# A change to a kernel

A Trainium2 kernel in raw Bass. Each change is traced through the code before it is run; then its result is given, and at the end why.

## The inputs

From the reference program:

~~~python
D_MODEL = 1024
BATCH = 1
SEQ = 512
DEPTH = 1
PLE_DIM = 256
NSA_HEADS = 8
NSA_KV_GROUPS = 2
NSA_REP = NSA_HEADS // NSA_KV_GROUPS
NSA_HEAD_DIM = 64
NSA_WIDTH = NSA_HEADS * NSA_HEAD_DIM
CMP_BLOCK = 32
CMP_STRIDE = 16
SEL_BLOCK = 64
N_SEL = 16
WINDOW = 512
SEL_Q_CHUNK = 16
MLA_HEADS = 8
Q_LORA = 256
KV_LORA = 128
QK_NOPE = 64
QK_ROPE = 32
V_DIM = 64
MLA_WIDTH = MLA_HEADS * V_DIM
ROPE_THETA = 10000.0
MAX_POS_OFFSET = 4096
D_FF = 2816
CONV_WIDTH = 3
Q_BLOCK = 128
EPS = 1e-6
NEG = -1e30
BIG = 1e9
IN_SIZES = (NSA_WIDTH, 6 * NSA_KV_GROUPS * NSA_HEAD_DIM, 3 * NSA_HEADS, Q_LORA, KV_LORA, QK_ROPE, 2 * D_MODEL)
N_IN = NSA_WIDTH + 6 * NSA_KV_GROUPS * NSA_HEAD_DIM + 3 * NSA_HEADS + Q_LORA + KV_LORA + QK_ROPE + 2 * D_MODEL
DEPTH_2 = 2
CHUNK = 64
N_A = DEPTH_2 // 2
N_B = DEPTH_2 - N_A
HGRN_EXPAND = 128
HGRN_HEADS = D_MODEL // 128
HGRN_FDIM = HGRN_HEADS * HGRN_EXPAND
HGRN_VDIM = D_MODEL // HGRN_HEADS
DIFF_HEADS = D_MODEL // 128
REL_BUCKETS = 32
def setup_inputs(seed=0):
    out = dict(first_inputs(seed))
    for name, value in second_inputs(seed + 1).items():
        if name != "x":
            out[name + "_2"] = value
    return out
def setup_inputs(seed=0):
    import zlib
    import numpy as np
    out = dict(_drawn_inputs(seed))
    spreads = {}
    factors = {'nsa_pos_k': 7.295,
     'nsa_ck_b1': 23.104,
     'nsa_cv_b1': 3.869,
     'mla_g_q': 3.298,
     'b_conv': 3.005,
     'b_norm_pre_2': 5.26,
     'b_norm_post_2': 2.934,
     'b_subln_2': 3.035}
    for name, (base, spread) in spreads.items():
        noise = np.random.default_rng([zlib.crc32(name.encode()), seed]).standard_normal(out[name].shape)
        drawn = base * np.exp(spread * noise) if base else spread * noise
        out[name] = jnp.asarray(drawn.astype(out[name].dtype))
    for name, factor in factors.items():
        out[name] = (out[name] * factor).astype(out[name].dtype)
    return out
~~~

## The kernel

This version passes the check below. Parts that the changes do not touch are left out, as marked.

~~~python
import math
from contextlib import ExitStack
import numpy as np
# ... lines 4 to 9 stand in the diff
ACT = mybir.ActivationFunctionType
AX_X = mybir.AxisListType.X
P = 128
T, D = 512, 1024
TT = T // P
KD = D // P
# ... lines 16 to 19 left out
CMP_L, CMP_S = 32, 16
# ... lines 21 to 24 left out
QK = NOPE + ROPE
O_KV = NH * DH
O_TOK = O_KV + 6 * G2 * DH
NTOK = 3 * NH + QL + KVL + ROPE
O_MERGE = O_TOK + NTOK
FF = 2816
NFF = FF // P
PLE = 256
THETA = 10000.0
HH = D // P
FF2 = 4 * D
NFF2 = FF2 // P
LEVELS = (1, 2, 4, 8, 16, 32, 64)
HW2 = T // 2
# ... lines 39 to 44 stand in the diff
TRI = 1280
STOP = None
def rel_segments():
    half = BUCKETS // 2
# ... lines 49 to 65 left out
    slots = []
# ... lines 67 to 102 left out
    for half in range(2):
# ... lines 104 to 132 left out
GROUPS = [("q", 4, "act"), ("kv01", 2, "act"), ("kv24", 2, "act"), ("kv35", 4, "vec"), ("tok", 8, "vec"),
# ... lines 134 to 136 left out
def group_table():
    at, by, out = 0, {"act": 0, "vec": 0, "conv": 0}, {}
    for name, n, reader in GROUPS:
        out[name] = (at, reader, by[reader])
        at += n
# ... lines 142 to 149 stand in the diff
    return u if u < U_DIFF else J_DIFF + (u - U_DIFF) // 2
def program(nc, t, out):
    with ExitStack() as ctx:
        ctx.enter_context(nc.allow_non_contiguous_dma(reason="a few hundred biases and positions, once"))
        def sb(name, shape, dt=F32):
            return ctx.enter_context(nc.sbuf_tensor(name, shape, dt))
        def sem(name):
# ... lines 157 to 167 stand in the diff
        small = sb("small", [P, 256])
        negh = sb("negh", [P, 8])
        lvmask = sb("lvmask", [P, len(LEVELS), HW2], U8)
        idmask = sb("idmask", [P, T], U8)
        def big(a, n):
            return BIG[:, a:a + n]
# ... lines 174 to 182 left out
        tok = big(14624, TT * NTOK).rearrange("p (t c) -> p t c", t=TT)
# ... lines 184 to 194 left out
        uT = BIG[:, :].rearrange("p (f t) -> p f t", t=T)
# ... lines 196 to 199 left out
        hQ, hF, hK = (big(4096 * i, 4096).rearrange("p (h t) -> p h t", h=HH) for i in range(3))
# ... lines 201 to 206 left out
        qp, ks = PB[:, 3584:4096], PB[:, 4096:4608]
        kst = PB[:, 4608:4608 + 384].rearrange("p (c k) -> p c k", c=3)
# ... lines 209 to 215 stand in the diff
        rbt = PB[0:2 * HH, 4480:4480 + BUCKETS]
        lamt = PB[:, 4608:4864].rearrange("p (a d) -> p a d", a=4)
        stage = PB[:, 0:5 * P].rearrange("p (a c) -> p a c", a=5)
# ... lines 219 to 225 stand in the diff
        pmin, psum_, prec = (small[:, a:a + 12].rearrange("p (b q) -> p b q", b=3) for a in (40, 52, 64))
        oss, orr = (small[:, a:a + 8].rearrange("p (b q) -> p b q", b=2) for a in (76, 84))
# ... lines 228 to 239 left out
        C_GAIN = {"mix": 0, "ffn": 8, "hgrn": 16, "mlp0": 24, "kv": 32, "dq": 40, "mlp1": 48}
        C_GQ, C_GKV, C_BCONV = 56, 58, 59
        NROW = 2 * FF // P
        C_CONV = C_BCONV + NROW
        CUT = 3 * NROW // 2
# ... lines 245 to 251 left out
        ring_full = [sem(f"ring_full{i}") for i in range(RING)]
        ring_used = sem("ring_used")
        consts = sem("consts")
        pool_chain, vec_chain, act_chain = sem("pool_chain"), sem("vec_chain"), sem("act_chain")
        cols_psum, cols_ready = sem("cols_psum"), sem("cols_ready")
        ss_ready, rstd_ready, xn_ready = sem("ss_ready"), sem("rstd_ready"), sem("xn_ready")
        tp_full, ht_act, ht_vec = sem("tp_full"), sem("ht_act"), sem("ht_vec")
# ... lines 259 to 264 stand in the diff
        trig_arg, trig_ready, gates_ready = sem("trig_arg"), sem("trig_ready"), sem("gates_ready")
        hid_psum, hid_ready, kvc_psum, kvc_ready = (sem(s) for s in ("hid_psum", "hid_ready", "kvc_psum", "kvc_ready"))
        cs_psum, cs_shift, cs_exp, cs_prob, pc_psum, pc_ready = (sem(s) for s in (
            "cs_psum", "cs_shift", "cs_exp", "cs_prob", "pc_psum", "pc_ready"))
        s_full, p_biased, p_exp, p_scaled = (sem(s) for s in ("s_full", "p_biased", "p_exp", "p_scaled"))
        pt_psum, pt_act, pt_vec, pv_done, o_evac = (sem(s) for s in ("pt_psum", "pt_act", "pt_vec", "pv_done", "o_evac"))
        mq_psum, mq_copied, mk_copied, mtok_done = (sem(s) for s in ("mq_psum", "mq_copied", "mk_copied", "mtok_done"))
        mt_psum, mt_evac = sem("mt_psum"), sem("mt_evac")
        conv_act, conv_vec, gelu_ready, u_ready = (sem(s) for s in ("conv_act", "conv_vec", "gelu_ready", "u_ready"))
        ps_free["conv"] = conv_vec
        pt_in_psum, ple_pt, gate_psum, gate_ready, eg_ready = (sem(s) for s in (
            "pt_in_psum", "ple_pt", "gate_psum", "gate_ready", "eg_ready"))
        relu_ready = sem("relu_ready")
        lv_ready, lv_psum, lv_masked, hs_ready = (sem(s) for s in ("lv_ready", "lv_psum", "lv_masked", "hs_ready"))
        kst_psum, kst_ready, kvs_psum, state_ready = (sem(s) for s in ("kst_psum", "kst_ready", "kvs_psum", "state_ready"))
        ho_psum, ho_ss, ho_r, on_ready, ot_psum, ot_evac = (sem(s) for s in (
            "ho_psum", "ho_ss", "ho_r", "on_ready", "ot_psum", "ot_evac"))
        rel_out, rel_in, hgz = sem("rel_out"), sem("rel_in"), sem("hgz")
        vec_lam, act_lam, merged = sem("vec_lam"), sem("act_lam"), sem("merged")
# ... lines 284 to 293 stand in the diff
            def __call__(self, ins):
# ... lines 295 to 298 left out
        def stop_at(name):
# ... lines 300 to 317 stand in the diff
            elif name == "nsa_ck_w1":
                n_used += 1
# ... lines 320 to 322 left out
            elif name in ("w_uq", "w_ukv"):
                slot_free.append((mq_psum, TT))
            elif name == "ple":
# ... lines 326 to 342 stand in the diff
            sp.wait_ge(stored, 16)
        @block.gpsimd
        def _(pool):
# ... lines 346 to 484 left out
            norm(5)
# ... lines 486 to 491 stand in the diff
            resid(5)
            if stop_at("diff"):
# ... lines 494 to 497 left out
        def _(act):
# ... lines 499 to 508 left out
            for j in range(3):
                for lo, hi in ((j * NROW, min((j + 1) * NROW, CUT)), (max(j * NROW, CUT), (j + 1) * NROW)):
                    if lo >= hi:
                        continue
                    part, r0 = (1, lo) if lo < CUT else (2, lo - CUT)
                    src = t["w_conv"][0][j].rearrange("(r c) -> r c", c=P)[lo - j * NROW:hi - j * NROW, :]
                    act.dma_start(stage[r0:r0 + hi - lo, part, :], src).then_inc(rows_in, 16)
            for j, name in enumerate(("nsa_pos_k", "nsa_pos_v")):
                for g2 in range(G2):
# ... lines 518 to 523 stand in the diff
                kind = NORMS[n]
                if kind != "raw":
                    k = n if n < 2 else n - 1
                    for tt in range(TT):
# ... lines 528 to 533 left out
                        a.activation(XN[:, tt, :], X[:, tt, :], ACT.Square, scale=float(D) ** -0.5,
# ... lines 535 to 554 stand in the diff
                    act.wait_ge(*((eg_ready, 2 * (tt + 1)) if r == 2 else (y_full, 4 * r + tt + 1)))
# ... lines 556 to 593 left out
            def head_out(base, h):
# ... lines 595 to 601 left out
                for tt in range(TT):
                    if i or tt:
                        act.wait_ge(ho_ss, 4 * i + tt)
                    a.activation(junk[:, :], bank[6][:, tt * P:(tt + 1) * P],
                                 ACT.Square, scale=float(P) ** -0.5,
# ... lines 607 to 613 stand in the diff
            for i, dst in enumerate((kcT, vcT)):
                evac("kv01", i, dst).then_inc(ps_free["act"], 1)
            for i, dst in enumerate((ksT, kwT)):
                evac("kv24", i, dst).then_inc(ps_free["act"], 1)
# ... lines 618 to 620 left out
            a.activation(gates[:, :, :], tok[:, :, 0:3 * NH], ACT.Sigmoid).then_inc(gates_ready, 1)
# ... lines 622 to 670 left out
            for j in range(NFF):
                if j >= 2:
                    act.wait_ge(u_ready, j - 1)
                for s in range(2):
                    f = s * NFF + j
                    wait_group("up", 2 * j + s)
# ... lines 677 to 684 stand in the diff
            norm(2)
# ... lines 686 to 691 stand in the diff
                    a.activation(gate[:, tt, h * HALF:(h + 1) * HALF], bank[2 * tt + h][:, :],
                                 ACT.Sigmoid).then_inc(gate_ready, 1)
            resid(2)
            if stop_at("ple"):
                return
# ... lines 697 to 708 stand in the diff
                    act.wait_ge(kvs_psum, h)
# ... lines 710 to 715 stand in the diff
            def mlp(name, l):
                base = NFF2 * l
                for f in range(NFF2):
                    n = base + f
                    if n >= 2:
# ... lines 721 to 734 stand in the diff
            exp(U_DIFF)
            exp(U_DIFF + 1)
            for h in range(HH + 2):
# ... lines 738 to 743 left out
                if 1 <= h <= HH:
# ... lines 745 to 750 stand in the diff
            norm(6)
            mlp("up1", 1)
            resid(6)
        @block.vector
        def _(vec):
            chain = Chain(vec, vec_chain)
            v = nc.vector
            def norm(n):
                kind = NORMS[n]
                if kind != "raw":
                    k = n if n < 2 else n - 1
                    for tt in range(TT):
# ... lines 763 to 781 stand in the diff
                    vec.wait_ge(yr_ready, 4 * r + tt + 1)
                    for h in range(2):
# ... lines 784 to 786 left out
                        src = gate[:, tt, h * HALF:(h + 1) * HALF] if r == 2 else bank[2 * tt + h][:, :]
# ... lines 788 to 838 left out
                v.tensor_copy(vsw[:, tt, :, :].rearrange("p j c -> p (j c)"), b[:, 0:256]).then_inc(ps_free["vec"], 1)
# ... lines 840 to 843 left out
                v.tensor_copy(tok[:, tt, 256 * s:256 * s + n], b[:, 0:n]).then_inc(ps_free["vec"], 1)
# ... lines 845 to 962 left out
                    v.tensor_tensor(mergedT[:, f, :], b[:, :], gm[:, f, :], ALU.mult).then_inc(ps_free["vec"], 1)
                else:
                    tmp = mtmp2[:, f % 2, :]
                    v.tensor_tensor(tmp, b[:, :], gm[:, KD + f, :], ALU.mult).then_inc(ps_free["vec"], 1)
# ... lines 967 to 973 left out
            for j in range(NFF):
                for s in range(2):
# ... lines 976 to 979 left out
                    for tap, sh in ((1, 1), (0, 2)):
                        ins = v.scalar_tensor_tensor(out=y[:, sh:T], in0=b[:, 0:T - sh], scalar=tapcol(tap, f),
                                                     in1=y[:, sh:T], op0=ALU.mult, op1=ALU.add)
                        if tap:
                            chain(ins)
# ... lines 985 to 997 stand in the diff
                    sl = gate[:, tt, h * HALF:(h + 1) * HALF]
                    v.tensor_tensor(sl, bank[2 * tt + h][:, :], sl, ALU.mult).then_inc(eg_ready, 1)
            resid(2)
# ... lines 1001 to 1010 stand in the diff
                i = base + h
                on = on_d if base else on_h
# ... lines 1013 to 1026 left out
            for h in range(HH):
# ... lines 1028 to 1072 left out
                v.tensor_tensor(ks, hK[:, h, :], sfx, ALU.mult).then_inc(hs_ready, 1)
# ... lines 1074 to 1076 left out
                for c in range(1, 3):
                    vec.wait_ge(state_ready, 3 * h + c)
                    v.scalar_tensor_tensor(out=state[:, c, :], in0=state[:, c - 1, :],
# ... lines 1080 to 1085 stand in the diff
            def mlp(name, l):
                for f in range(NFF2):
                    n = NFF2 * l + f
# ... lines 1089 to 1102 stand in the diff
            for m in range(2 * HH):
                chain(v.memset(bias_master(m)[0:DH, T - DH:T], MASKED))
# ... lines 1105 to 1107 left out
            for h in range(HH + 1):
# ... lines 1109 to 1126 left out
                    turned(J_DIFF + h)
                if h + 1 < HH:
# ... lines 1129 to 1134 stand in the diff
            norm(6)
            mlp("up1", 1)
            resid(6)
        @block.tensor
        def _(pe):
# ... lines 1140 to 1147 stand in the diff
                    pe.wait_ge(ps_free[GT[name][1]], GT[name][2] + i - 3)
                elif i == 0:
                    for e in ("act", "vec"):
                        before = sum(c for nm, c, r in GROUPS if r == e and GT[nm][0] < n)
# ... lines 1152 to 1160 stand in the diff
                else:
# ... lines 1162 to 1174 stand in the diff
                        s = slot(name, i // 2)
                        w = s.rearrange("p (k c) -> p k c", k=KD)
                    b = group(name, i)
                    for k in range(KD):
                        lhs = w[:, k, (i % 2) * P:(i % 2 + 1) * P] if weights is None else weights(s, i, k)
                        ins = m.matmul(b[:, :], lhs, x[:, k, :], start=(k == 0), stop=(k == KD - 1))
                    ins.then_inc(ps_full, 1)
            def token_major(name, i, cols, x, si):
                s = slot(name, si)[:, 0:KD * cols].rearrange("p (k c) -> p k c", k=KD)
                for tt in range(TT):
                    b = group(name, i + tt)
                    for k in range(KD):
# ... lines 1187 to 1192 stand in the diff
                    for j in range(2):
                        k = 2 * i + j
                        for tt in range(TT):
                            for h in range(2):
                                ins = m.matmul(bank[2 * tt + h][:, :], x[:, k, tt * P:(tt + 1) * P],
                                               s[:, j * D + h * HALF:j * D + (h + 1) * HALF],
                                               start=(k == 0), stop=(k == nk - 1))
                            if k == nk - 1:
                                ins.then_inc(s_last, 1)
                    if i < nk // 2 - 1:
                        ins.then_inc(ring_used, 1)
# ... lines 1204 to 1369 left out
            for i in range(16):
# ... lines 1371 to 1379 left out
                ins.then_inc(ps_full, 1)
            pe.wait_ge(merged, KD)
            rows_out("w_o", KD, mergedT, y_full)
# ... lines 1383 to 1398 stand in the diff
            pe.wait_ge(p_in, 16)
            for k in range(2):
                for tt in range(TT):
# ... lines 1402 to 1408 stand in the diff
                for h in range(2):
# ... lines 1410 to 1412 left out
                ins.then_inc(y_full, 1)
            if stop_at("ple"):
                return
            def head_turn(base, h):
                pe.wait_ge(on_ready, base + h + 1)
                if base + h:
                    pe.wait_ge(ot_evac, base + h)
                for tt in range(TT):
# ... lines 1421 to 1432 stand in the diff
            for h in range(HH):
# ... lines 1434 to 1463 left out
                for c in range(TT):
# ... lines 1465 to 1467 left out
                    if c:
                        pe.wait_ge(state_ready, 3 * h + c)
                        ins = m.matmul(dst, qp[:, c * P:(c + 1) * P], state[:, c - 1, :], start=False, stop=True)
# ... lines 1471 to 1491 stand in the diff
                h, mm = divmod(i, 2)
# ... lines 1493 to 1496 left out
            for h in range(HH + 2):
# ... lines 1498 to 1512 left out
                    ins.then_inc(pv_done, 1)
# ... lines 1514 to 1520 stand in the diff
def build(nc, names, tensors, out):
# ... lines 1522 to 1528 left out
def kernel(**inputs):
# ... lines 1530 to 1533 left out
    for name in _INS:
        a = np.ascontiguousarray(inputs[name])
        arrays[f"in_{name}_dram"] = a
        args.append(nc.dram_tensor(f"in_{name}_dram", a.shape, mybir.dt.from_np(a.dtype), kind="ExternalInput").ap())
# ... lines 1538 to 1541 left out
~~~

## The check

Each version is built for the chip and then run in the instruction-level simulator with its race detector on. The run must end, and the outputs must be finite and agree with the reference within bounds. A version can fail by a data race, a semaphore race, a deadlock, NaN or inf, wrong values, a read of memory that it has not written, or a refusal by the build. The simulator fills memory that was never written with NaN and refuses most reads of bytes that still belong to an earlier tile.

## Change 1, to the kernel above

~~~diff
--- before.py
+++ after.py
@@ -4,6 +4,7 @@
 import concourse.bass as bass
 from concourse import mybir
 F32 = mybir.dt.float32
+F32R = mybir.dt.float32r
 I32 = mybir.dt.int32
 U8 = mybir.dt.uint8
 ALU = mybir.AluOpType
@@ -39,6 +40,7 @@
 BUCKETS, MAXDIST = 32, 128
 LAM_INIT = 0.8 - 0.6 * math.exp(-0.3 * 1)
 RING, SLOT = 5, 2048
+RAW, HL = 2, 3
 HALF = D // 2
 QOFF = {3: 0, 2: 512, 0: 896, 1: 1024}
 QORDER = (3, 2, 0, 1)
@@ -142,8 +144,11 @@
         by[reader] += n
     return out
 GT = group_table()
+NEXT = (None, "up", "ple_gate", "hq", "up0", "dk", "up1")
 NORMS = ("mix", "ffn", "raw", "hgrn", "mlp0", "kvq", "mlp1")
+ROWS = {"w_o": KD, "down": NFF, "ple_gate": KD, "h_out": KD, "down0": NFF2, "d_out": KD, "down1": NFF2}
 UNITS_NSA, UNITS_MLA, UNITS_DIFF = 2 * NH, MH, 2 * HH
+TOKEN_MAJOR = ("hi", "hg", "dv")
 J_MLA, J_DIFF = UNITS_NSA, UNITS_NSA + UNITS_MLA
 U_DIFF = J_DIFF
 def job_of(u):
@@ -157,11 +162,21 @@
             return ctx.enter_context(nc.semaphore(name))
         bank = [ctx.enter_context(nc.psum_tensor(f"bank{i}", [P, 512], F32)) for i in range(8)]
         X = sb("X", [P, TT, D])
-        HT = sb("HT", [P, KD, T])
-        ring = sb("ring", [P, RING, SLOT])
         BIG = sb("BIG", [P, 8 * 2048])
-        GM = sb("GM", [P, 8192])
-        PB = sb("PB", [P, 5 * TRI])
+        with ExitStack() as first:
+            def sb1(name, shape):
+                return first.enter_context(nc.sbuf_tensor(name, shape, F32))
+            HT = sb1("HT", [P, KD, T])
+            GM = sb1("GM", [P, 8192])
+            PB = sb1("PB", [P, 5 * TRI])
+            ring = sb1("ring", [P, RING, SLOT])
+        HXh = sb("HXh", [P, KD, T], F32R)
+        HX2h = sb("HX2h", [P, KD, T], F32R)
+        HXl = sb("HXl", [P, KD, T], F32R)
+        HX2l = sb("HX2l", [P, KD, T], F32R)
+        sb("pb_rest", [P, 5 * TRI - KD * T])
+        raw = sb("raw", [P, RAW, SLOT])
+        WHL = sb("WHL", [P, HL, 2, D], F32R)
         GB = sb("GB", [P, D])
         ident = sb("ident", [P, P])
         cols = sb("cols", [P, 300])
@@ -209,7 +224,6 @@
         state = PB[:, 4992:4992 + 384].rearrange("p (c k) -> p c k", c=3)
         dK, dQ = (big(4096 * i, 4096).rearrange("p (h t) -> p h t", h=HH) for i in range(2))
         dV = big(8192, 4096).rearrange("p (t d) -> p t d", t=TT)
-        HT2 = GM[:, 0:4096].rearrange("p (k t) -> p k t", k=KD)
         on_h, on_d = (x.rearrange("p (b t c) -> p b t c", b=2, t=TT) for x in (PB[:, 5376:6400], GM[:, 0:1024]))
         subg = sb("subg", [P, 2, P])
         vec16 = PB[0:2 * HH, 3 * TRI:3 * TRI + 640]
@@ -219,7 +233,7 @@
         junk = sb("junk", [P, P])
         rel_dram = nc.dram_tensor("rel_dram", [2 * HH, P, 641], F32)
         def bias_master(m):
-            return GM[:, 4096 + 512 * m:4608 + 512 * m] if m < 8 else big(12288 + 512 * (m - 8), 512)
+            return GM[:, 512 * m:512 * (m + 1)] if m >= 8 else big(12288 + 512 * m, 512)
         ss, rstd = small[:, 0:4], small[:, 4:8]
         yss, yms, yr = small[:, 8:16], small[:, 16:20], small[:, 20:24]
         mss, mr = small[:, 24:32], small[:, 32:40]
@@ -259,6 +273,8 @@
         y_full, yss_ready, yr_ready = sem("y_full"), sem("yss_ready"), sem("yr_ready")
         t_full, x_ready, gain_in = sem("t_full"), sem("x_ready"), sem("gain_in")
         ps_full = sem("ps_full")
+        w_hi, w_lo, x_hi, x_lo = sem("w_hi"), sem("w_lo"), sem("x_hi"), sem("x_lo")
+        dq_hi, dq_lo = sem("dq_hi"), sem("dq_lo")
         ps_free = {"act": sem("ps_free_act"), "vec": sem("ps_free_vec")}
         mss_ready, mr_ready, mtok_ready = sem("mss_ready"), sem("mr_ready"), sem("mtok_ready")
         mct_psum, mct_ready = sem("mct_psum"), sem("mct_ready")
@@ -284,10 +300,23 @@
         stored = sem("stored")
         slots = weight_slots(t)
         slot_at = {(name, i): n for n, (name, i, _) in enumerate(slots)}
-        full_after, added = [], [0] * RING
+        n0 = slot_at["up", 0]
+        def place(n):
+            return n % RING if n < n0 else (n - n0) % RAW
+        full_after, added, before, held = [], [0] * RING, [], {}
         for n, (_, _, parts) in enumerate(slots):
-            added[n % RING] += 16 * len(parts)
-            full_after.append(added[n % RING])
+            added[place(n)] += 16 * len(parts)
+            full_after.append(added[place(n)])
+            before.append(held.get(place(n)))
+            held[place(n)] = n
+            if n == n0 - 1:
+                under = [held[RAW + i] for i in range(HL)]
+        units, unit_at = [], {}
+        for n, (name, i, _) in enumerate(slots):
+            if n >= n0 and name != "ple":
+                for j in range(2):
+                    unit_at[name, 2 * i + j] = len(units)
+                    units.append((n, j))
         class Chain:
             def __init__(self, eng, s):
                 self.eng, self.s, self.n = eng, s, 0
@@ -300,18 +329,30 @@
             return STOP == name
         def ycount(r, tt):
             return 8 * r + 2 * tt - (tt if r == 2 else 4 if r > 2 else 0)
-        slot_free, n_used = [], 0
+        slot_free, unit_free, n_used = [], [], 0
         outs = {"w_o": (y_full, 4), "down": (y_full, 8), "ple_gate": (gate_psum, 4), "h_out": (y_full, 16),
                 "down0": (y_full, 20), "d_out": (y_full, 24), "down1": (y_full, 28)}
         for n, (name, i, _) in enumerate(slots):
             g0 = GT[name][0] if name in GT else None
-            if name in outs:
+            if n >= n0 and name != "ple":
+                for j in range(2):
+                    if name in outs and 2 * i + j == ROWS[name] - 1:
+                        unit_free.append(outs[name])
+                    elif name in outs or name in TOKEN_MAJOR and j == 0:
+                        n_used += 1
+                        unit_free.append((ring_used, n_used))
+                    elif name in TOKEN_MAJOR:
+                        unit_free.append((ps_full, g0 + 4 * (i + 1)))
+                    else:
+                        unit_free.append((ps_full, g0 + 2 * i + j + 1))
+                slot_free.append((w_lo, len(unit_free)))
+            elif name in outs:
                 if n + 1 < len(slots) and slots[n + 1][0] == name:
                     n_used += 1
                     slot_free.append((ring_used, n_used))
                 else:
                     slot_free.append(outs[name])
-            elif name in ("kv35", "tok", "hi", "hg", "dv"):
+            elif name in ("kv35", "tok"):
                 slot_free.append((ps_full, g0 + 4 * (i + 1)))
             elif name in ("br_nsa", "br_mla"):
                 slot_free.append((ps_full, GT["br"][0] + 8 * i + (8 if name == "br_mla" else 4)))
@@ -326,17 +367,32 @@
                 slot_free.append((y_full, 12))
             else:
                 slot_free.append((ps_full, g0 + 2 * (i + 1)))
+        last = len(slots)
+        last = last if STOP is None else slot_at[{"mix": "up", "ffn": "ple_gate", "ple": "hq", "hgrn": "up0", "diff": "up1"}[STOP], 0]
+        n_units = sum(1 for n, _ in units if n < last)
+        def raw_unit(w):
+            n, j = units[w]
+            s = raw[:, place(n), :]
+            if slots[n][0] in ROWS or slots[n][0] in TOKEN_MAJOR:
+                return s[:, j * D:(j + 1) * D], lambda part: WHL[:, w % HL, part, :]
+            return s.rearrange("p (k a c) -> p k a c", k=KD, a=2)[:, :, j, :], \
+                lambda part: WHL[:, w % HL, part, :].rearrange("p (k c) -> p k c", k=KD)
+        def ht0(n):
+            return 8 * n - 4
+        x0, nx = {}, 0
+        for name in ("down", "h_out", "down0", "d_out", "down1"):
+            x0[name] = nx
+            nx += ROWS[name]
         block = ctx.enter_context(nc.Block())
         @block.sync
         def _(sp):
             sp.dma_start(X[:, :, :], t["x"][0].rearrange("(t p) d -> p t d", p=P)).then_inc(x_in, 16)
-            last = len(slots) if STOP is None else slot_at[{"mix": "up", "ffn": "ple_gate", "ple": "hq", "hgrn": "up0", "diff": "up1"}[STOP], 0]
             for n, (name, i, parts) in enumerate(slots[:last]):
-                if n >= RING:
-                    sp.wait_ge(*slot_free[n - RING])
-                s = ring[:, n % RING, :]
+                if before[n] is not None:
+                    sp.wait_ge(*slot_free[before[n]])
+                s = ring[:, place(n), :] if n < n0 else raw[:, place(n), :]
                 for view, src in parts:
-                    sp.dma_start(view(s), src).then_inc(ring_full[n % RING], 16)
+                    sp.dma_start(view(s), src).then_inc(ring_full[place(n)], 16)
             nres = 7 if STOP is None else {"mix": 1, "ffn": 2, "ple": 3, "hgrn": 4, "diff": 6}[STOP]
             sp.wait_ge(x_ready, 4 * nres)
             sp.dma_start(out[0].rearrange("(t p) d -> p t d", p=P), X[:, :, :]).then_inc(stored, 16)
@@ -486,6 +542,8 @@
             pool.wait_ge(rel_out, 16)
             pool.wait_ge(tp_full, 8 * 6)
             for m in range(2 * HH):
+                if m == HH:
+                    pool.wait_ge(ps_full, GT["dv"][0] + 16)
                 src = bass.AP(rel_dram, m * P * 641 + P - 1, [[640, P], [1, T]])
                 pool.dma_start(bias_master(m), src).then_inc(rel_in, 16)
             head_stats(HH, HH)
@@ -518,6 +576,31 @@
                     act.dma_start(stage[0:CMP_L, 3 + j, g2 * DH:(g2 + 1) * DH], t[name][0]).then_inc(rows_in, 16)
             def copy(dst, src, **k):
                 return a.activation(dst, src, ACT.Copy, **k)
+            done = [0]
+            def split(w):
+                while done[0] <= min(w, n_units - 1):
+                    u = done[0]
+                    act.wait_ge(ring_full[place(units[u][0])], full_after[units[u][0]])
+                    act.wait_ge(*(unit_free[u - HL] if u >= HL else slot_free[under[u]]))
+                    src, dst = raw_unit(u)
+                    copy(dst(0), src).then_inc(w_hi, 1)
+                    done[0] += 1
+            def rows_split(name, x, ready):
+                nk, w = ROWS[name], unit_at[name, 0]
+                def high(k):
+                    act.wait_ge(*ready(k))
+                    if k >= KD:
+                        act.wait_ge(*unit_free[w + k - KD])
+                    copy(HXh[:, k % KD, :], x[:, k, :]).then_inc(x_hi, 1)
+                for k in range(4):
+                    high(k)
+                    if k == 1:
+                        split(w + 2)
+                for k in range(nk):
+                    if k + 4 < nk:
+                        high(k + 4)
+                    if k < nk - 1:
+                        split(w + k + HL)
             def wait_group(name, i):
                 act.wait_ge(ps_full, GT[name][0] + i + 1)
             def norm(n):
@@ -535,20 +618,24 @@
                                      accum_out=ss[:, tt:tt + 1]).then_inc(ss_ready, 1)
                 if n == 0:
                     act.wait_ge(cols_ready, 1)
-                for kt in range(0, KD, 2):
+                    for kt in range(0, KD, 2):
+                        act.wait_ge(tp_full, kt + 1)
+                        c = C_GAIN[kind] + kt
+                        copy(HT[:, kt, :], bank[4 + kt % 4][:, :], scale=cols[:, c:c + 1]).then_inc(ht_act, 1)
+                    return
+                split(unit_at[NEXT[n], 0] + 1)
+                for kt in range(KD):
                     act.wait_ge(tp_full, 8 * n + kt + 1)
                     src = bank[4 + kt % 4][:, :]
                     if kind == "raw":
-                        copy(HT[:, kt, :], src).then_inc(ht_act, 1)
-                    elif kind == "kvq":
-                        copy(HT[:, kt, :], src, scale=cols[:, C_GAIN["kv"] + kt:C_GAIN["kv"] + kt + 1]) \
-                            .then_inc(act_chain, 1)
-                        chain.n += 1
-                        copy(HT2[:, kt, :], src, scale=cols[:, C_GAIN["dq"] + kt:C_GAIN["dq"] + kt + 1]) \
-                            .then_inc(ht_act, 1)
-                    else:
-                        c = C_GAIN[kind] + kt
-                        copy(HT[:, kt, :], src, scale=cols[:, c:c + 1]).then_inc(ht_act, 1)
+                        copy(HXh[:, kt, :], src).then_inc(ht_act, 1)
+                        continue
+                    c = C_GAIN["kv" if kind == "kvq" else kind] + kt
+                    copy(HXh[:, kt, :], src, scale=cols[:, c:c + 1]).then_inc(ht_act, 1)
+                    if kind == "kvq":
+                        c = C_GAIN["dq"] + kt
+                        copy(HX2h[:, kt, :], src, scale=cols[:, c:c + 1]).then_inc(dq_hi, 1)
+                split(unit_at[NEXT[n], 0] + 2)
             def resid(r):
                 for tt in range(TT):
                     n = ycount(r, tt)
@@ -607,7 +694,7 @@
                                  accum_out=oss[:, i % 2, tt:tt + 1]).then_inc(ho_ss, 1)
             def head_evac(base, h):
                 act.wait_ge(ot_psum, base + h + 1)
-                copy(HT[:, h, :], bank[7][:, :]).then_inc(ot_evac, 1)
+                copy((dQ if base else hQ)[:, h, :], bank[7][:, :]).then_inc(ot_evac, 1)
             norm(0)
             for r in range(R4):
                 evac("q", r, qT[:, r, :], scale=-(DH ** -0.5)).then_inc(ps_free["act"], 1)
@@ -677,8 +764,11 @@
                     a.activation(cv[:, j % 2, s, :], bank[(GT["up"][0] + 2 * j + s) % 4][:, :], ACT.Identity,
                                  bias=cols[:, C_BCONV + f:C_BCONV + f + 1],
                                  scale=tapcol(2, f)).then_inc(conv_act, 1)
+                    if f < 2 * NFF - 1:
+                        split(unit_at["up", 2 * j + s] + HL)
                 act.wait_ge(conv_vec, 2 * j + 1)
                 a.activation(cv[:, j % 2, 2, :], cv[:, j % 2, 0, :], ACT.Gelu_apprx_tanh).then_inc(gelu_ready, 1)
+            rows_split("down", uT, lambda k: (u_ready, k + 1))
             resid(1)
             if stop_at("ffn"):
                 return
@@ -686,6 +776,8 @@
             for k in range(2):
                 act.wait_ge(pt_in_psum, k + 1)
                 copy(pT[:, k, :], bank[k][:, :]).then_inc(ple_pt, 1)
+            for k in range(KD - 1):
+                split(unit_at["ple_gate", k] + HL)
             for tt in range(TT):
                 act.wait_ge(gate_psum, tt + 1)
                 for h in range(2):
@@ -697,12 +789,20 @@
             norm(3)
             for h in range(HH):
                 evac("hq", h, hQ[:, h, :], ACT.Silu).then_inc(ps_free["act"], 1)
+                split(unit_at["hq", h] + HL)
             for h in range(HH):
                 chain(evac("hf", h, hF[:, h, :], ACT.Sigmoid))
                 evac("hf", h, hK[:, h, :], ACT.Sigmoid, scale=-1.0).then_inc(ps_free["act"], 1)
+                split(unit_at["hf", h] + HL)
+            for i in range(8):
+                split(unit_at["hi", i] + HL)
             for i in range(16):
                 s, tt = divmod(i, TT)
+                if tt == 0:
+                    split(unit_at["hg", 2 * s] + HL)
                 evac("hg", i, hG[:, tt, 256 * s:256 * (s + 1)], ACT.Silu).then_inc(ps_free["act"], 1)
+                if tt == TT - 1:
+                    split(unit_at["hg", 2 * s + 1] + HL)
             for h in range(HH):
                 act.wait_ge(kst_psum, h + 1)
                 if h:
@@ -710,6 +810,7 @@
                 copy(kst[:, :, :].rearrange("p c k -> p (c k)"), bank[4][:, 0:384]).then_inc(kst_ready, 1)
                 head_out(0, h)
                 head_evac(0, h)
+            rows_split("h_out", hQ, lambda k: (ot_evac, k + 1))
             resid(3)
             if stop_at("hgrn"):
                 return
@@ -721,14 +822,21 @@
                         act.wait_ge(u_ready, NFF + n - 1)
                     evac(name, f, PB[:, 3072 + 512 * (n % 2):3584 + 512 * (n % 2)], ACT.Relu) \
                         .then_inc(ps_free["act"], 1)
+                    if f < NFF2 - 1:
+                        split(unit_at[name, f] + HL)
+                rows_split(f"down{l}", uT, lambda k: (u_ready, NFF + NFF2 * l + k + 1))
             norm(4)
             mlp("up0", 0)
             resid(4)
             norm(5)
             for h in range(HH):
                 evac("dk", h, dK[:, h, :]).then_inc(ps_free["act"], 1)
+                split(unit_at["dk", h] + HL)
+            for i in range(8):
+                split(unit_at["dv", i] + HL)
             for h in range(HH):
                 evac("dq", h, dQ[:, h, :], scale=-(DH ** -0.5)).then_inc(ps_free["act"], 1)
+                split(unit_at["dq", h] + HL)
             act.wait_ge(lam_in, 32)
             act.wait_ge(vec_lam, 1)
             a.activation(lam[:, 2:4], lam[:, 0:2], ACT.Exp).then_inc(act_lam, 1)
@@ -745,6 +853,7 @@
                     head_out(HH, h - 1)
                 if h >= 2:
                     head_evac(HH, h - 2)
+            rows_split("d_out", dQ, lambda k: (ot_evac, HH + k + 1))
             resid(5)
             if stop_at("diff"):
                 return
@@ -763,19 +872,54 @@
                         vec.wait_ge(rstd_ready, 4 * k + tt + 1)
                         v.tensor_scalar(XN[:, tt, :], X[:, tt, :], rstd[:, tt:tt + 1], None,
                                         ALU.mult).then_inc(xn_ready, 1)
-                for kt in range(1, KD, 2):
-                    vec.wait_ge(tp_full, 8 * n + kt + 1)
+                if n == 0:
+                    for kt in range(1, KD, 2):
+                        vec.wait_ge(tp_full, kt + 1)
+                        c = C_GAIN[kind] + kt
+                        v.tensor_scalar(HT[:, kt, :], bank[4 + kt % 4][:, :], cols[:, c:c + 1], None,
+                                        ALU.mult).then_inc(ht_vec, 1)
+                    return
+                split(unit_at[NEXT[n], 0] + 1)
+                for kt in range(KD):
+                    vec.wait_ge(ht_act, ht0(n) + kt + 1)
                     src = bank[4 + kt % 4][:, :]
+                    high = HXh[:, kt, :].bitcast(F32)
                     if kind == "raw":
-                        v.tensor_copy(HT[:, kt, :], src).then_inc(ht_vec, 1)
-                    elif kind == "kvq":
-                        c = C_GAIN["kv"] + kt
-                        chain(v.tensor_scalar(HT[:, kt, :], src, cols[:, c:c + 1], None, ALU.mult))
+                        v.tensor_tensor(HXl[:, kt, :], src, high, ALU.subtract).then_inc(ht_vec, 1)
+                        continue
+                    c = C_GAIN["kv" if kind == "kvq" else kind] + kt
+                    v.scalar_tensor_tensor(out=HXl[:, kt, :], in0=src, scalar=cols[:, c:c + 1], in1=high,
+                                           op0=ALU.mult, op1=ALU.subtract).then_inc(ht_vec, 1)
+                    if kind == "kvq":
+                        vec.wait_ge(dq_hi, kt + 1)
                         c = C_GAIN["dq"] + kt
-                        v.tensor_scalar(HT2[:, kt, :], src, cols[:, c:c + 1], None, ALU.mult).then_inc(ht_vec, 1)
-                    else:
-                        c = C_GAIN[kind] + kt
-                        v.tensor_scalar(HT[:, kt, :], src, cols[:, c:c + 1], None, ALU.mult).then_inc(ht_vec, 1)
+                        v.scalar_tensor_tensor(out=HX2l[:, kt, :], in0=src, scalar=cols[:, c:c + 1],
+                                               in1=HX2h[:, kt, :].bitcast(F32), op0=ALU.mult,
+                                               op1=ALU.subtract).then_inc(dq_lo, 1)
+                split(unit_at[NEXT[n], 0] + 2)
+            done = [0]
+            def split(w):
+                while done[0] <= min(w, n_units - 1):
+                    u = done[0]
+                    vec.wait_ge(w_hi, u + 1)
+                    src, dst = raw_unit(u)
+                    v.tensor_tensor(dst(1), src, dst(0).bitcast(F32), ALU.subtract).then_inc(w_lo, 1)
+                    done[0] += 1
+            def rows_split(name, x):
+                nk, w = ROWS[name], unit_at[name, 0]
+                def low(k):
+                    vec.wait_ge(x_hi, x0[name] + k + 1)
+                    v.tensor_tensor(HXl[:, k % KD, :], x[:, k, :], HXh[:, k % KD, :].bitcast(F32),
+                                    ALU.subtract).then_inc(x_lo, 1)
+                for k in range(4):
+                    low(k)
+                    if k == 1:
+                        split(w + 2)
+                for k in range(nk):
+                    if k + 4 < nk:
+                        low(k + 4)
+                    if k < nk - 1:
+                        split(w + k + HL)
             def resid(r):
                 vec.wait_ge(gain_in, 16 * (r + 1))
                 for tt in range(TT):
@@ -985,13 +1129,18 @@
                             chain.settle()
                         else:
                             ins.then_inc(conv_vec, 1)
+                    if f < 2 * NFF - 1:
+                        split(unit_at["up", 2 * j + s] + HL)
                 vec.wait_ge(conv_vec, 2 * j + 2)
                 vec.wait_ge(gelu_ready, j + 1)
                 v.tensor_tensor(uT[:, j, :], cv[:, j % 2, 2, :], cv[:, j % 2, 1, :], ALU.mult).then_inc(u_ready, 1)
+            rows_split("down", uT)
             resid(1)
             if stop_at("ffn"):
                 return
             norm(2)
+            for k in range(KD - 1):
+                split(unit_at["ple_gate", k] + HL)
             for tt in range(TT):
                 vec.wait_ge(y_full, 8 + tt + 1)
                 for h in range(2):
@@ -1001,10 +1150,19 @@
             if stop_at("ple"):
                 return
             norm(3)
+            for name in ("hq", "hf"):
+                for h in range(HH):
+                    split(unit_at[name, h] + HL)
             for i in range(16):
                 s, tt = divmod(i, TT)
+                if tt == 0:
+                    split(unit_at["hi", 2 * s] + HL)
                 b = wait_group("hi", i)
                 v.tensor_copy(hI[:, tt, 256 * s:256 * (s + 1)], b[:, 0:256]).then_inc(ps_free["vec"], 1)
+                if tt == TT - 1:
+                    split(unit_at["hi", 2 * s + 1] + HL)
+            for i in range(8):
+                split(unit_at["hg", i] + HL)
             vec.wait_ge(hgz, 1)
             chain(v.memset(klv[:, :, :], 0.0))
             def gated(base, h, gain, g):
@@ -1080,6 +1238,7 @@
                                            scalar=pfx[:, c * P + P - 1:c * P + P], in1=bank[5][:, c * P:(c + 1) * P],
                                            op0=ALU.mult, op1=ALU.add).then_inc(state_ready, 1)
                 gated(0, h, subg[:, 0, :], hG[:, :, h * P:(h + 1) * P])
+            rows_split("h_out", hQ)
             resid(3)
             if stop_at("hgrn"):
                 return
@@ -1089,14 +1248,25 @@
                     vec.wait_ge(ps_free["act"], GT[name][2] + f + 1)
                     r = PB[:, 3072 + 512 * (n % 2):3584 + 512 * (n % 2)]
                     v.tensor_tensor(uT[:, f, :], r, r, ALU.mult).then_inc(u_ready, 1)
+                    if f < NFF2 - 1:
+                        split(unit_at[name, f] + HL)
+                rows_split(f"down{l}", uT)
             norm(4)
             mlp("up0", 0)
             resid(4)
             norm(5)
+            for h in range(HH):
+                split(unit_at["dk", h] + HL)
             for i in range(16):
                 s, tt = divmod(i, TT)
+                if tt == 0:
+                    split(unit_at["dv", 2 * s] + HL)
                 b = wait_group("dv", i)
                 v.tensor_copy(dV[:, tt, 256 * s:256 * (s + 1)], b[:, 0:256]).then_inc(ps_free["vec"], 1)
+                if tt == TT - 1:
+                    split(unit_at["dv", 2 * s + 1] + HL)
+            for h in range(HH):
+                split(unit_at["dq", h] + HL)
             vec.wait_ge(act_lam, 1)
             chain(v.tensor_scalar(lam[:, 4:5], lam[:, 3:4], lam[:, 2:3], -LAM_INIT, ALU.subtract, ALU.add))
             vec.wait_ge(rel_in, 16 * 2 * HH)
@@ -1129,6 +1299,7 @@
                     biased(u + 3, bias_master(2 * h + 3))
                 if h:
                     gated(HH, h - 1, subg[:, 1, :], None)
+            rows_split("d_out", dQ)
             resid(5)
             if stop_at("diff"):
                 return
@@ -1140,8 +1311,12 @@
             m = nc.tensor
             def slot(name, i=0):
                 n = slot_at[name, i]
-                pe.wait_ge(ring_full[n % RING], full_after[n])
-                return ring[:, n % RING, :]
+                pe.wait_ge(ring_full[place(n)], full_after[n])
+                return ring[:, place(n), :] if n < n0 else raw[:, place(n), :]
+            def unit(name, i):
+                w = unit_at[name, i]
+                pe.wait_ge(w_lo, w + 1)
+                return WHL[:, w % HL, 0, :], WHL[:, w % HL, 1, :]
             def group(name, i):
                 n = GT[name][0] + i
                 if i >= 4:
@@ -1152,9 +1327,11 @@
                         if before:
                             pe.wait_ge(ps_free[e], before)
                 return bank[n % 4]
-            def ht_ready(n):
-                pe.wait_ge(ht_act, 4 * (n + 1))
-                pe.wait_ge(ht_vec, 4 * (n + 1))
+            def x_wait(n, k):
+                if n == 5.5:
+                    pe.wait_ge(dq_lo, k + 1)
+                elif n is not None:
+                    pe.wait_ge(ht_vec, ht0(n) + k + 1)
             def norm(n):
                 if NORMS[n] == "raw":
                     pe.wait_ge(x_ready, 4 * n)
@@ -1162,13 +1339,17 @@
                     pe.wait_ge(xn_ready, 4 * ((n if n < 2 else n - 1) + 1))
                 src = X if NORMS[n] == "raw" else XN
                 for kt in range(KD):
-                    if kt >= 4:
-                        pe.wait_ge((ht_act, ht_vec)[kt % 2], 4 * n + (kt - 4) // 2 + 1)
+                    if kt >= 4 and n == 0:
+                        pe.wait_ge((ht_act, ht_vec)[kt % 2], (kt - 4) // 2 + 1)
+                    elif kt >= 4:
+                        x_wait(5.5 if n == 5 else n, kt - 4)
                     for tt in range(TT):
                         ins = m.transpose(bank[4 + kt % 4][:, tt * P:(tt + 1) * P], src[:, tt, kt * P:(kt + 1) * P],
                                           ident[:, :])
                     ins.then_inc(tp_full, 1)
-                ht_ready(n)
+                if n == 0:
+                    pe.wait_ge(ht_act, 4)
+                    pe.wait_ge(ht_vec, 4)
             def feature_major(name, n, x, weights=None):
                 for i in range(n):
                     if i % 2 == 0:
@@ -1187,6 +1368,51 @@
                         ins = m.matmul(b[:, 0:cols], x[:, k, tt * P:(tt + 1) * P], s[:, k, :], start=(k == 0),
                                        stop=(k == KD - 1))
                     ins.then_inc(ps_full, 1)
+            def split_features(name, n, norm=None, x=(HXh, HXl)):
+                for i in range(n):
+                    wh, wl = (w.rearrange("p (k c) -> p k c", k=KD) for w in unit(name, i))
+                    b = group(name, i)
+                    for k in range(KD):
+                        if i == 0:
+                            x_wait(norm, k)
+                        m.matmul(b[:, :], wh[:, k, :], x[0][:, k, :], start=(k == 0), stop=False)
+                        m.matmul(b[:, :], wh[:, k, :], x[1][:, k, :], start=False, stop=False)
+                        ins = m.matmul(b[:, :], wl[:, k, :], x[0][:, k, :], start=False, stop=(k == KD - 1))
+                    ins.then_inc(ps_full, 1)
+            def split_tokens(name):
+                for s in range(D // 256):
+                    for half in range(2):
+                        wh, wl = (w.rearrange("p (k c) -> p k c", k=KD // 2) for w in unit(name, 2 * s + half))
+                        for tt in range(TT):
+                            b = group(name, 4 * s + tt) if half == 0 else bank[(GT[name][0] + 4 * s + tt) % 4]
+                            for k in range(KD // 2):
+                                xh, xl = (x[:, half * KD // 2 + k, tt * P:(tt + 1) * P] for x in (HXh, HXl))
+                                first, end = half + k == 0, half == 1 and k == KD // 2 - 1
+                                m.matmul(b[:, 0:256], xh, wh[:, k, :], start=first, stop=False)
+                                m.matmul(b[:, 0:256], xh, wl[:, k, :], start=False, stop=False)
+                                ins = m.matmul(b[:, 0:256], xl, wh[:, k, :], start=False, stop=end)
+                            if half == 1:
+                                ins.then_inc(ps_full, 1)
+                            elif tt == TT - 1:
+                                ins.then_inc(ring_used, 1)
+            def split_rows(name, s_last, norm=None):
+                nk = ROWS[name]
+                for k in range(nk):
+                    wh, wl = unit(name, k)
+                    if norm is None:
+                        pe.wait_ge(x_lo, x0[name] + k + 1)
+                    elif k == 0:
+                        x_wait(norm, KD - 1)
+                    for tt in range(TT):
+                        xh, xl = (x[:, k % KD, tt * P:(tt + 1) * P] for x in (HXh, HXl))
+                        for i, (x, w) in enumerate(((xh, wh), (xh, wl), (xl, wh))):
+                            for h in range(2):
+                                ins = m.matmul(bank[2 * tt + h][:, :], x, w[:, h * HALF:(h + 1) * HALF],
+                                               start=(k == 0 and i == 0), stop=(k == nk - 1 and i == 2))
+                        if k == nk - 1:
+                            ins.then_inc(s_last, 1)
+                    if k < nk - 1:
+                        ins.then_inc(ring_used, 1)
             def rows_out(name, nk, x, s_last):
                 for i in range(nk // 2):
                     s = slot(name, i)
@@ -1383,16 +1609,10 @@
             if stop_at("mix"):
                 return
             norm(1)
-            for j in range(NFF):
-                w = slot("up", j).rearrange("p (k a c) -> p k a c", k=KD, a=2)
-                for i in (2 * j, 2 * j + 1):
-                    b = group("up", i)
-                    for k in range(KD):
-                        ins = m.matmul(b[:, :], w[:, k, i % 2, :], HT[:, k, :], start=(k == 0), stop=(k == KD - 1))
-                    ins.then_inc(ps_full, 1)
+            split_features("up", 2 * NFF, 1)
             pe.wait_ge(conv_vec, 2 * NFF)
             pe.wait_ge(u_ready, NFF)
-            rows_out("down", NFF, uT, y_full)
+            split_rows("down", y_full)
             if stop_at("ffn"):
                 return
             norm(2)
@@ -1402,7 +1622,7 @@
                     ins = m.transpose(bank[k][:, tt * P:(tt + 1) * P], ptok[:, tt, k * P:(k + 1) * P], ident[:, :])
                 ins.then_inc(pt_in_psum, 1)
             pe.wait_ge(ple_pt, 2)
-            rows_out("ple_gate", KD, HT, gate_psum)
+            split_rows("ple_gate", gate_psum, 2)
             s = slot("ple")
             for tt in range(TT):
                 pe.wait_ge(gate_ready, 2 * (tt + 1))
@@ -1421,12 +1641,10 @@
                     ins = m.transpose(bank[7][:, tt * P:(tt + 1) * P], (on_d if base else on_h)[:, h % 2, tt, :], ident[:, :])
                 ins.then_inc(ot_psum, 1)
             norm(3)
-            feature_major("hq", 8, HT)
-            feature_major("hf", 8, HT)
-            for i in range(4):
-                token_major("hi", 4 * i, 256, HT, i)
-            for i in range(4):
-                token_major("hg", 4 * i, 256, HT, i)
+            split_features("hq", 8, 3)
+            split_features("hf", 8)
+            split_tokens("hi")
+            split_tokens("hg")
             pe.wait_ge(ps_free["act"], GT["hg"][2] + 16)
             pe.wait_ge(ps_free["vec"], GT["hi"][2] + 16)
             NL = len(LEVELS)
@@ -1471,21 +1689,20 @@
                 ins.then_inc(ho_psum, 1)
                 head_turn(0, h)
             pe.wait_ge(ot_evac, HH)
-            rows_out("h_out", KD, HT, y_full)
+            split_rows("h_out", y_full)
             if stop_at("hgrn"):
                 return
             def mlp(l):
                 norm(4 + 2 * l)
-                feature_major(f"up{l}", NFF2, HT)
+                split_features(f"up{l}", NFF2, 4 + 2 * l)
                 pe.wait_ge(ps_free["act"], GT[f"up{l}"][2] + NFF2)
                 pe.wait_ge(u_ready, NFF + NFF2 * (l + 1))
-                rows_out(f"down{l}", NFF2, uT, y_full)
+                split_rows(f"down{l}", y_full)
             mlp(0)
             norm(5)
-            feature_major("dk", 8, HT)
-            for i in range(4):
-                token_major("dv", 4 * i, 256, HT, i)
-            feature_major("dq", 8, HT2)
+            split_features("dk", 8, 5)
+            split_tokens("dv")
+            split_features("dq", 8, 5.5, (HX2h, HX2l))
             pe.wait_ge(ps_free["act"], GT["dq"][2] + 8)
             pe.wait_ge(ps_free["vec"], GT["dv"][2] + 16)
             def diff_scores(i):
@@ -1514,7 +1731,7 @@
                 if h >= 2:
                     head_turn(HH, h - 2)
             pe.wait_ge(ot_evac, 2 * HH)
-            rows_out("d_out", KD, HT, y_full)
+            split_rows("d_out", y_full)
             if stop_at("diff"):
                 return
             mlp(1)
~~~

### Trace

1. Hunks in order.
- Constants: `F32R`, `RAW, HL = 2, 3`, `NEXT`, `ROWS`, `TOKEN_MAJOR`.
- Memory: HT, GM, PB and ring are allocated in a nested stack that closes. HXh, HX2h, HXl, HX2l, `pb_rest`, raw and WHL follow. `HT2` goes and `bias_master` moves.
- Semaphores: w_hi, w_lo, x_hi, x_lo, dq_hi, dq_lo.
- Slots: `place`, `before`, `under`, `units`, `unit_free`; the sync loop uses `place` and `before`.
- Pool: a wait before master 8.
- Act: `split`, `rows_split`, a new `norm`; `head_evac` writes hQ or dQ.
- Vec: the low parts.
- PE: `split_features`, `split_tokens`, `split_rows`, `x_wait`.

2. Space. The nested set is 16384 + 32768 + 25600 + 40960 = 115712 bytes per partition. The new set is 4·16384 + 9216 + 16384 + 24576 = 115712, so growth is zero. With stacked addresses, HXh covers HT, HX2h covers GM[0:4096], HXl covers GM[4096:8192], HX2l covers PB[0:4096], raw covers ring slots 0–1 and WHL covers slots 2–4. The aliasing is deliberate, so every write needs an order against the old name.

3. Ring hand-over. `under = [held[RAW + i] ...]` names the last holders of slots 2, 3, 4, and units 0–2 wait `slot_free[under[u]]` before act writes WHL. The first two `up` loads wait `slot_free[before[n]]`, with `before[n]` the last ring holder of slots 0 and 1. Later raw loads wait `(w_lo, len(unit_free))`: for `up` slot 0 that is w_lo 2. Vec increments w_lo after w_hi, so both readers of the raw bytes are done. The `ple` slot keeps its own `(y_full, 12)`.

4. Does `ring_used` still count correctly? Rows add one per unit except the last, tokens one for half 0. The PE increments `if k < nk - 1` and `elif tt == TT - 1` in half 0, in the same order. The final row unit uses `outs[name]`, the second token half uses `g0 + 4 * (i + 1)`. These agree.

5. Could the splits deadlock? In `up`, after f act calls split(f+3), which needs unit f finished; act has already waited for group f. Raw holds four units: unit 2j+4 needs slot j reloaded, hence w_lo for 2j and 2j+1, which vec gave earlier. At f=42 the split reaches unit 45, the second unit of `down`. `rows_split` then does high 0–1, split(w+2), high 2–4, split(w+3). The last needs PE unit 0, which needs x_lo 1 and w_lo w+1, both already issued. At k=4, high(8) waits unit 0. The last call, k=20, reaches w+23, unit 1 of the next matrix; the next norm takes unit 2 after its copies. Vec follows the same order. No cycle appears.

6. Tokens. Act runs split(hi i+3) ahead; vec splits before evacuating group 0. Unit hi 0 finishes after half 0 of four banks and needs no evacuation from its own four groups. For s=1, `group(name, 4)` waits evacuations vec has already made. Half 1 reuses the same bank with start False, and the four open groups lie in four banks, so no `first_mm` clears another's bits. This closes.

7. Counts in norms. Norm 0 gives four on ht_act and four on ht_vec; the others give eight. ht0(1)=4, ht0(6)=44, matching `8 * n - 4`. PE reuse of bank 4+kt%4 waits for vec's read of kt-4; norm 5 waits dq_lo, after both act copies. `split_features` waits every k at i=0, and `ple_gate` waits k=7. The removed `ht_ready` is covered.

8. Row operands. HXh may be overwritten at k≥8 only after `unit_free[w + k - KD]`; for k=8, unit 0. At k=0 act has already waited for every `up` group, so HXh and HXl have no pending reader. Vec's read of uT, hQ or dQ follows x_hi. `head_evac` overwrites hQ[:, h] after PE has turned head h; dQ[:, h] after its scores, in PE order.

9. Masters m≥8 now lie in GM[4096:8192], which is HXl. dk and dv read HXl; `pool.wait_ge(ps_full, GT["dv"][0] + 16)` closes it. dq reads HX2h and HX2l. The later `d_out` low parts follow vec's own bias reads. Masters m<8 lie at BIG 12288–16383, past dV's end; tp_full 48 comes after all of down0.

10. Legality. Low parts take one PSUM input at most, the other from SBUF; both parts of each matmul pair are F32R and banks are F32. Outputs have 512 or 256 columns, within a bank. Dropping only the low-by-low product is numerically mild. Layouts agree: feature units are [8,128], token halves [4,256], row units 1024 wide.

11. Norm 5: act signals ht_act after HXh, then reads the same bank again for HX2h. Vec waits only `ht_act` before its first read of that bank. Can they overlap? Yes, nothing orders act's second read against vec's first. Both are reads, so values are not in conflict as data. The Trainium skill's PSUM page says reads against reads from two engines on one bank and quadrant do collide on silicon. Whether the simulator's detector counts two reads is not shown; this remains a real doubt.

12. HX2l covers PB[3840:4096], where `vec16` also starts. The lines that fill `vec16` and issue its DMA are left out; pool's `rel_out` wait comes after its norm(5). If that DMA were late, vec's kt=7 write could meet it. The homes of gate and hG are left out too. No guess is made.

13. Weighing. Waits, counts and aliases close on the printed lines. The riskiest new access is masters 8–15 over HXl, closed by the dv wait. The remaining doubt is the shared bank read in norm 5, then the unseen PB and GM users; either would surface as a data race. The forecast is a pass with moderate confidence.

Verdict before the run: it passes the check (chance of passing: 60 in 100).

### Result

The version failed with a data race.

~~~text
PsumBankConflict: PSUM bank conflict (core 0): DVE READ(bank4) and the earlier Activation READ(bank4) both use PSUM bank 4, partitions 0-31, and nothing orders them: the earlier instruction is Activation instruction #772 and engine DVE is only synchronized with Activation instructions through #771.
Prior Instruction I-3082 : ACT Activation out=[dt.float32r@HX2h_set:[[4096, 128], [1, 512]]] in=[dt.float32@bank4_set:[[512, 128], [1, 512]], 0, dt.float32@cols_set+40:[[300, 128], [1, 1]], 0] func=ActivationFunctionType.Copy  update:S[dq_hi]++1
Current Instruction I-6624 : DVE TensorScalarPtr wait:S[ht_act]>=37 out=[dt.float32r@HXl_set:[[4096, 128], [1, 512]]] in=[dt.float32@bank4_set:[[512, 128], [1, 512]], dt.float32@cols_set+32:[[300, 128], [1, 1]], dt.float32@HXh_set:[[4096, 128], [1, 512]]] op0=AluOpType.mult reverse0=False op1=AluOpType.subtract reverse1=False apply_transpose=False is_tensor_scalar_addr=False is_scalar_tensor_tensor=True is_tensor_tensor_scan=False negate_second_output=False  update:S[ht_vec]++1
~~~

## Trying a fix

Step 11 found it. At `ht_act` 37, which is `ht0(5) + 1`, only the `HXh` copy is done; the message's Activation #772 is the `HX2h` copy, still reading bank4 and signalling `dq_hi`. The first Vector read needs that signal too.

~~~diff
--- before.py
+++ after.py
@@ -883,4 +883,6 @@
                 for kt in range(KD):
                     vec.wait_ge(ht_act, ht0(n) + kt + 1)
+                    if kind == "kvq":
+                        vec.wait_ge(dq_hi, kt + 1)
                     src = bank[4 + kt % 4][:, :]
                     high = HXh[:, kt, :].bitcast(F32)
@@ -892,5 +894,4 @@
                                            op0=ALU.mult, op1=ALU.subtract).then_inc(ht_vec, 1)
                     if kind == "kvq":
-                        vec.wait_ge(dq_hi, kt + 1)
                         c = C_GAIN["dq"] + kt
                         v.scalar_tensor_tensor(out=HX2l[:, kt, :], in0=src, scalar=cols[:, c:c + 1],
~~~

Both Vector reads of a bank now follow both Activation reads. Activation signals `dq_hi` without needing those Vector reads, so no cycle is added, and no count or size changes. Other norms have one Activation read per tile. A fault may have been hidden behind this one: `HX2l` at kt=7 covers the start of `vec16`, whose users are left out. That keeps the chance moderate. Chance of passing: 70 in 100.

The patched version passed the check.

The run bears out the cause: with both Activation reads of a bank ahead of the first Vector read in norm 5, the check passes, though the patched version was not run on a chip. The patch cures the fault and keeps the whole split. It gives up one overlap: the `HXl` subtraction of a tile no longer runs beside that tile's `HX2h` copy. The forecast's doubt over `vec16` rested on left-out lines, and no race showed there.

## Why change 1 failed

Two engines may not touch one PSUM bank and quadrant at once, and the Trainium skill's PSUM page counts a ScalarE read with a VectorE read: `PSUM_COLLISION` is raised and colliding readers mostly get wrong data. On hardware the values would be at risk if the two reads overlapped (not run). The earlier kernel split the kt by parity: Activation took banks 4 and 6, the vector engine 5 and 7.

The trace in hindsight. Step 11 discounted its own finding with "Both are reads, so values are not in conflict as data", and treated the detector's view of two reads as unknown. Step 13 went on to write "Waits, counts and aliases close on the printed lines", which is false for the wait in norm 5, ranked masters 8–15 as the riskiest new access and forecast a pass.

The PSUM page that step 11 cited says that colliding reads return wrong data. The check runs with a race detector on and names a data race among the failures. That made a failure the better forecast, although how the detector treats two reads was shown only by the run.

Step 7's check of the PE's reuse of the bank through `dq_lo` holds. It does not bear on the Vector engine's own wait, where step 11 rightly found that nothing orders the two reads. The doubts in step 12 rest on lines that the patched version leaves alone, and it passed.

To carry over. When one engine reads a PSUM bank twice and signals after the first read, check that its second read and another engine's access to the same bank and quadrant are ordered, whichever of them goes first. Reads against reads count, by the message and the PSUM page.
